# Two-block stack with gated convolution, feed-forward layers and dilated softmax attention

A Trainium2 kernel in Tile, and a series of changes to it. Each change is traced through the code, then its result is given.

The kernel runs a list of jobs: a job with loads fetches raw weights by DMA, splits them into a rounded high part on the scalar engine and a low remainder on the vector or GpSimd engine, and multiplies both parts on the tensor engine into PSUM. The input projections of the feed-forward and attention parts are gp_job calls, which form seven block products from KV["XO"], the tiles that gen_ops fills from XQ. Epilogues, attention units and gate multiplies are functions in the deque side_q, which is popped from the left between matmul steps; need(key) pops it until that key is in done. Tiles of one tag share that tag's slots, and a tile takes its slot at its first write, once an earlier holder has had its last access. Waits between engines are generated from the reads and writes of each tile.

## The inputs

The reference program's inputs, by name, type and shape:

~~~text
x: float32 [1, 1024, 1024]
meta_tokens: float32 [16, 1024]
pre_mix_norm: float32 [1, 1024]
w_in: float32 [1, 1024, 2560]
conv_a_w: float32 [1, 3, 512]
conv_b_w: float32 [1, 31, 512]
conv_b_bias: float32 [1, 512]
ln_b_gain: float32 [1, 512]
ln_b_bias: float32 [1, 512]
w_out: float32 [1, 1024, 1024]
post_mix_norm: float32 [1, 1024]
pre_ffn_norm: float32 [1, 1024]
w_gate: float32 [1, 1024, 2816]
w_up: float32 [1, 1024, 2816]
w_down: float32 [1, 2816, 1024]
post_ffn_norm: float32 [1, 1024]
mem_2: float32 [1, 256, 1024]
norm_g_2: float32 [1, 1024]
w_in_2: float32 [1, 1024, 3584]
w_out_2: float32 [1, 1024, 1024]
mem_norm_g_2: float32 [1, 1024]
w_mem_kv_2: float32 [1, 1024, 512]
diff_lambda_q1_2: float32 [0, 64]
diff_lambda_k1_2: float32 [0, 64]
diff_lambda_q2_2: float32 [0, 64]
diff_lambda_k2_2: float32 [0, 64]
diff_subln_g_2: float32 [0, 128]
final_norm_g_2: float32 [1024]
~~~

## The kernel

This version passes the check below. Parts that the changes do not touch are left out, as marked.

~~~python
from collections import deque
from contextlib import ExitStack
import numpy as np
import concourse.bass as bass
import concourse.tile as tile
from concourse import mybir
from concourse._compat import with_exitstack
F32 = mybir.dt.float32
F32R = mybir.dt.float32r
AF = mybir.ActivationFunctionType
OP = mybir.AluOpType
AX = mybir.AxisListType
PSUM = bass.MemoryType.PSUM
P = 128
D = 1024
T = 1024
H = 512
Q = 256
NK = 8
EXT = 1044
E3 = 348
LEAD = 20
GW = 1054
NFF = 22
NPAIR = NFF // 2
NPAGE = 6
RING = 8
DIL = (1, 4, 16)
NEG8 = -8.0e30
OFF = {0: (5, 13, 21, 29), 2: (5, 13, 21, 29)}
SC_CB, SC_CA, SC_CBIAS, SC_LNG, SC_LNB, SC_PRE, SC_MEMG, SC_END = 0, 124, 136, 140, 144, 148, 156, 164
class Slots:
    def __init__(self, pool, prefix, n, cols):
        self.pool, self.cols = pool, cols
        self.free_tags = deque(f"{prefix}{i}" for i in range(n))
        self.held = {}
    def get(self):
        if not self.free_tags: raise IndexError([v[1] for v in self.held.values()])
        tag = self.free_tags.popleft()
        t = self.pool.tile([P, self.cols], F32, name=tag)
        self.held[id(t)] = (t, tag)
        return t
    def put(self, *tiles):
        for t in tiles:
            _, tag = self.held.pop(id(t))
            self.free_tags.append(tag)
class Job:
    def __init__(self, loads, steps):
        self.loads, self.steps, self.raws = loads, steps, None
class Step:
    def __init__(self, preps, mm, post=None, side=1):
        self.preps, self.mm, self.post, self.side = preps, mm, post, side
class Pipe:
    def __init__(self, jobs, side):
        self.jobs, self.side = jobs, side
        self.flat = [(ji, s) for ji, j in enumerate(jobs) for s in j.steps]
    def load(self, ji):
        if ji < len(self.jobs) and self.jobs[ji].raws is None:
            self.jobs[ji].raws = [f() for f in self.jobs[ji].loads]
# ... lines 60 to 78 left out
class Meter:
    def __init__(self, eng, fixed, rate, lead=None):
        self.eng, self.fixed, self.rate, self.lead, self.t = eng, fixed, rate, lead, 0.0
    def cost(self, out):
        n = 1
        for d in out.shape[1:]:
            n *= d
        return self.fixed + self.rate * n
    def after(self, out):
        return max(self.t, self.lead.t if self.lead else 0.0) + self.cost(out)
    def __getattr__(self, name):
        f = getattr(self.eng, name)
# ... lines 91 to 101 left out
        return g
def r32(ap):
    return ap.bitcast(F32R)
def f32(ap):
    return ap.bitcast(F32)
def v4(ap, c):
    return ap.rearrange("p (k c) -> p k c", c=c)
@with_exitstack
def two_block_stack(ctx: ExitStack, tc: tile.TileContext, xT, xnat, w_in, scal, w_out, gains,
                    w_gate, w_up, w_down, memT, memnat, w_in2, w_out2, w_mk, w_mv, abias, ident_d, out):
    nc = tc.nc
    PE = Meter(nc.tensor, 0.0, 0.42)
    V = Meter(nc.vector, 69.0, 1.042, PE)
    G = Meter(nc.gpsimd, 147.0, 2.106, PE)
    def either(**k):
        (V if V.after(k["out"]) <= G.after(k["out"]) else G).tensor_tensor(**k)
    def pool(name, bufs, side="left"):
        cm = tc.tile_pool(name=name, bufs=bufs, side=side, reuse_waits="tile")
        return cm, cm.__enter__()
    def ppool(name, bufs):
        cm = tc.tile_pool(name=name, bufs=bufs, space=PSUM, reuse_waits="tile")
        return cm, cm.__enter__()
    def close(cm):
        cm.__exit__(None, None, None)
    sb = ctx.enter_context(tc.tile_pool(name="sb", bufs=1))
    st = ctx.enter_context(tc.tile_pool(name="st", bufs=1))
    sm = ctx.enter_context(tc.tile_pool(name="sm", bufs=4))
    ct = ctx.enter_context(tc.tile_pool(name="ct", bufs=1))
    dr = ctx.enter_context(tc.tile_pool(name="dr", bufs=1, space=bass.MemoryType.DRAM))
    h1_d = dr.tile([T, D], F32, name="h1_d")
    h2_d = dr.tile([T, D], F32, name="h2_d")
    key_d = dr.tile([6, P, 4, H], F32, name="key_d")
    val_d = dr.tile([6, P, 4, P], F32, name="val_d")
    stat_d = [dr.tile([H, 3, 8], F32, name=f"stat_d{c}") for c in range(2)]
    ra_cm, ra = pool("ra", 1, "right")
    rz_cm, rz = pool("rz", 1, "right")
    scl = rz.tile([P, SC_END], F32, name="scl")
    ident = sb.tile([P, P], F32, name="ident")
    eps6 = sb.tile([P, 1], F32, name="eps6")
    eps5 = sb.tile([P, 1], F32, name="eps5")
    XQ = sb.tile([P, 4, D], F32, name="XQ")
    km = sb.tile([P, 2, Q], F32, name="km")
    vm = sb.tile([P, 2, Q], F32, name="vm")
    nc.sync.dma_start(out=scl, in_=scal)
    V.memset(eps6, 1e-6)
    V.memset(eps5, 1e-5)
    def sc(base, i):
        return scl[:, base + i:base + i + 1]
    def load_raw(src, cols=None):
        def f():
            raw = st.tile([P, D], F32, name="raw", bufs=4)
            nc.sync.dma_start(out=raw if cols is None else v4(raw, cols), in_=src)
            return raw
        return f
    def split(src):
        hi = st.tile([P, H], F32R, name="wh", bufs=RING)
        lo = st.tile([P, H], F32R, name="wl", bufs=RING)
        nc.scalar.activation(out=hi, in_=src, func=AF.Copy)
        either(out=lo, in0=src, in1=f32(hi), op=OP.subtract)
        return hi, lo
    def split_part(i, a, n=H):
        return lambda raws: split(raws[i][:, a:a + n])
    def sumsq(src, ss, dump=None):
        if dump is None:
            dump = st.tile([P, D], F32, name="gt")[:, :src.shape[-1]]
        nc.scalar.activation(out=dump, in_=src, func=AF.Square, accum_out=ss)
    def rstd_of(ss, name, n=1):
        rs = sm.tile([P, n], F32, name=f"rs_{name}", bufs=4 if n == 1 else 1)
        nc.scalar.activation(out=rs, in_=ss, func=AF.Sqrt, scale=1.0 / D, bias=eps6)
        V.reciprocal(out=rs, in_=rs)
        return rs
    def load_gain(p_, i, name):
        g = p_.tile([P, D], F32, name=name)
        nc.sync.dma_start(out=g, in_=gains[i:i + 1, :].to_broadcast([P, D]))
        return g
    side_q = deque()
    done = set()
    def side():
        if side_q:
            side_q.popleft()()
    def mark(key):
        side_q.append(lambda: done.add(key))
    def need(key):
        while key is not None and key not in done:
            side_q.popleft()()
    x_cm, xp = pool("xp", 1)
    pg = Slots(ra, "pg", NPAGE, GW)
    Z = rz.tile([P, 4, T], F32, name="Z")
    YA1 = rz.tile([P, 4, H], F32, name="YA1")
    ones = rz.tile([P, P], F32, name="ones")
    V.memset(ones, 1.0 / 512.0)
    YA = [v4(XQ[:, 0:2].rearrange("p a b -> p (a b)"), H), YA1]
    X_H = xp.tile([P, NK, EXT], F32R, name="X_H")
    X_L = xp.tile([P, NK, EXT], F32R, name="X_L")
    ps1_cm, ps1 = ppool("ps1", 2)
    ps3_cm, ps3 = ppool("ps3", 2)
    def load_x(job):
        job.raws = [st.tile([P, D], F32, name="raw", bufs=4) for _ in range(2)]
        def weights_part(i, a, n):
            nc.sync.dma_start(out=job.raws[i][:, a:a + n], in_=w_in[16 - 4 * i, :, a:a + n])
        weights_part(0, 0, H)
        for k in range(NK):
            xr = pg.get()
            nc.sync.dma_start(out=xr[:, :EXT], in_=xT[:, k, :])
            nc.scalar.activation(out=X_H[:, k], in_=xr[:, :EXT], func=AF.Copy, scale=sc(SC_PRE, k))
            V.scalar_tensor_tensor(out=X_L[:, k], in0=xr[:, :EXT], scalar=sc(SC_PRE, k),
                                   in1=f32(X_H[:, k]), op0=OP.mult, op1=OP.subtract)
            pg.put(xr)
            if k == 2:
                weights_part(0, H, H)
        weights_part(1, 0, D)
    def row_squares():
        S["sg", 0], S["vv"] = pg.get(), pg.get()
        nc.sync.dma_start(out=ident, in_=ident_d)
        ss = sm.tile([P, 9], F32, name="ss9", bufs=1)
        for i in range(9):
            xr = pg.get()
            nc.sync.dma_start(out=xr[:, :D], in_=xnat[i * P:(i + 1) * P, :])
            sumsq(xr[:, :D], ss[:, i:i + 1], xr[:, :D])
            pg.put(xr)
        S["rs"] = rstd_of(ss, "in", 9)
    def make_R():
        rs = S["rs"]
        R = S["R"] = pg.get()
        for a, n in ((0, 4), (4, 4), (8, 1)):
            pt = ps1.tile([P, H], F32, name="p1")
# ... lines 228 to 233 left out
    def run_taps(n):
        for _ in range(min(n, len(taps))):
            taps.popleft()()
    def add_taps(pair, a, n, z2, last):
        part, off = {}, OFF[pair[0]]
        def tap(j, i):
# ... lines 240 to 246 left out
            elif i in off:
                for h in range(0, n, H):
                    t = st.tile([P, H], F32, name="S", bufs=3)
# ... lines 250 to 258 left out
        for i in range(31):
            for j in pair:
                taps.append(lambda j=j, i=i: tap(j, i))
    def e3(t, off=0):
        return v4(t[:, off:off + EXT], E3)
    def in_steps(ri, post, ext=True, early=None):
        box = {}
        def mm(h):
            def f(slots):
                if h == 0:
                    box["ps"] = ps3.tile([P, 3, H], F32, name="p3")
# ... lines 270 to 282 left out
    def gate_sig(sg):
        nc.scalar.activation(out=sg[:, :EXT], in_=sg[:, :EXT], func=AF.Sigmoid)
        either(out=sg[:, :EXT], in0=sg[:, :EXT], in1=S["R"][:, :EXT], op=OP.mult)
# ... lines 286 to 295 left out
    def new_g(j):
        g = GT[j] = pg.get()
        G.memset(g[:, 0:10], 0.0)
        return g
# ... lines 300 to 307 left out
    def post_val(j):
        def f(ps):
# ... lines 310 to 317 left out
            if j == 1:
                add_taps((0, 1), 0, T, lambda j: ct.tile([P, D], F32, name="su", bufs=2), True)
            if j == 3:
                for c in range(2):
                    box = {}
                    def z2(j, box=box):
                        if not box:
                            box["t"] = st.tile([P, D], F32, name="gt")
                        return box["t"][:, (j - 2) * H:(j - 1) * H]
# ... lines 327 to 329 left out
        def f(ps):
            cs = S["cs"] = pg.get()
            nc.scalar.activation(out=e3(cs), in_=ps, func=AF.Copy)
            either(out=cs[:, :EXT], in0=cs[:, :EXT], in1=S["R"][:, :EXT], op=OP.mult)
# ... lines 334 to 347 left out
    def post_b(j):
        def f(ps):
            for c in range(2):
                V.tensor_tensor(out=YA[c][:, j], in0=ps[:, c], in1=C3[j][:, c * H:(c + 1) * H], op=OP.mult)
        return f
# ... lines 353 to 356 left out
    def mem_first():
        mem_prep()
        mem_half(0)
    def job_ch(j):
        return Job([load_raw(w_in[4 + j]), load_raw(w_in[8 + j])],
                   in_steps(0, post_c(j)) + in_steps(1, post_h(j), early=mem_first if j == 3 else None))
    def job_b(j):
        return Job([load_raw(w_in[j])], in_steps(0, post_b(j), False))
    jobs += [job_ch(0), job_ch(1), job_b(0), job_ch(2), job_b(1), job_ch(3), job_b(2), job_b(3)]
    KV = {}
    PS = {}
# ... lines 368 to 378 left out
    def open_xo():
        close(KV["t1_cm"])
        KV["xo_cm"], xo = pool("xo", 1)
        KV["xo"] = xo
        KV["XO"] = [(xo.tile([P, 4, Q], F32R, name=f"xoh{i}"), xo.tile([P, 4, Q], F32R, name=f"xol{i}")) for i in range(7)]
    def mbank():
        return PS["m"].tile([P, H], F32, name="m")
    def obank():
        return PS["o"].tile([P, H], F32, name="o")
    def mem_prep():
        ssm = sm.tile([P, 2], F32, name="ssm", bufs=1)
        for i in range(2):
            raw = ct.tile([P, D], F32, name="su", bufs=2)
# ... lines 392 to 394 left out
    def mem_half(h):
        pp = pg if h == 0 else KV["t1"]
        mp, lp = pp.get(), pp.get()
        raw = ct.tile([P, D], F32, name="su", bufs=2)
# ... lines 399 to 406 left out
    def kv_post_k(m):
        rmb = KV["rmb"]
        V.tensor_tensor(out=km[:, m], in0=KV["k"][m][:, :Q], in1=rmb[:, :Q], op=OP.mult)
# ... lines 410 to 437 left out
        def post_k(m):
            return (lambda: kv_post_k(m)) if h == 1 else None
        def post_v():
            for t in range(2):
                nc.scalar.activation(out=vm[:, t], in_=KV["v"][t][:, :Q], func=AF.Copy, scale=KV["rs"][:, t:t + 1])
# ... lines 443 to 447 left out
    LNS = {}
    def channel_sum(parts):
        a, b = (st.tile([P, H], F32, name="S", bufs=3) for _ in range(2))
# ... lines 451 to 454 left out
    def ln1(c):
# ... lines 456 to 460 left out
        for h in range(2):
            sq = ct.tile([P, 2, H], F32, name="su", bufs=2)
            nc.scalar.activation(out=sq, in_=zc[:, 2 * h:2 * h + 2], func=AF.Square)
            LNS["sq"] += [sq[:, 0], sq[:, 1]]
    def ln2(c):
        a, ps, pt = channel_sum(LNS["sq"]), mbank(), mbank()
        rs = sm.tile([P, 4], F32, name="rs_ln", bufs=1)
# ... lines 468 to 478 left out
        def __init__(self, srcs, get, put):
            self.todo, self.get, self.put, self.live = deque(srcs), get, put, deque()
# ... lines 481 to 487 left out
        def take(self):
            while len(self.live) < 2 and self.todo:
                self.prep()
            return self.live[0][1:]
        def drop(self):
            self.put(self.live.popleft()[0])
# ... lines 494 to 513 left out
    EPI = {(0, 0): (4, (0, 1, 3, 4, 7)), (0, 1): (5, (0, 1, 3, 4, 8)), (1, 0): (6, (0, 1, 3, 4, 9)), (1, 1): (3, (0, 1, 2, 3, 5))}
    def epilogue(c, mixes, get_res, gp, gn, res_src, spill, bank, sp, offs, done=None):
        state = [dict() for _ in range(4)]
        def a(t):
            s = state[t]
            s["ss"] = sm.tile([P, 2], F32, name="ss", bufs=6)
# ... lines 520 to 533 left out
        def e(t):
            s = state[t]
            V.scalar_tensor_tensor(out=mixes[t], in0=s["res"], scalar=s["rs"], in1=gn, op0=OP.mult, op1=OP.mult)
            s["put"]()
# ... lines 538 to 553 left out
    def gen_ops():
        b11, b12, b21, b22 = (XQ[:, i] for i in range(4))
        box = {}
        def flat(t):
            return t.rearrange("p k c -> p (k c)")
        def put(i, src):
            hi, lo = KV["XO"][i]
            nc.scalar.activation(out=flat(hi), in_=src, func=AF.Copy)
            either(out=flat(lo), in0=src, in1=f32(flat(hi)), op=OP.subtract)
        def sub(o, a, b):
            either(out=o, in0=a, in1=b, op=OP.subtract)
        def f0():
            box["g"] = st.tile([P, D], F32, name="gt")
            put(0, b11)
            sub(b12, b12, b11)
        def f1():
            sub(box["g"], b22, b12)
            put(1, box["g"])
        def f2():
            sub(b11, box["g"], b11)
            put(2, b11)
        def f3():
            put(3, b12)
        def f4():
            sub(box["g"], b21, box["g"])
            put(4, b21)
        def f5():
            put(5, box["g"])
        def f6():
            put(6, b22)
        return [f0, f1, f2, f3, f4, f5, f6]
    def gp_job(src0, src1, sink, side=1, after=None):
        S_ = {}
        def s_tile():
            return st.tile([P, H], F32, name="S", bufs=3)
        def p0(r):
            return split(r[0][:, :H])
# ... lines 591 to 596 left out
        def p2(r):
            S_[3] = s_tile()
            either(out=S_[3], in0=r[0][:, :H], in1=r[1][:, :H], op=OP.subtract)
            return split(S_[3])
        def p3(r):
            return split(S_[1])
        def p4(r):
            return split(r[0][:, H:])
        def p5(r):
            return split(r[1][:, H:])
        def p6(r):
            S_[4] = s_tile()
            either(out=S_[4], in0=r[0][:, H:], in1=S_[2], op=OP.subtract)
            return split(S_[4])
        B = {}
# ... lines 612 to 620 left out
        C = {}
        def add(name, i, other):
            C[name] = KV["mx"].tile([P, Q], F32, name=name)
            V.tensor_tensor(out=C[name], in0=B[i], in1=C[other], op=OP.add)
        def q0():
            sink.begin()
            C["cp"] = KV["mx"].tile([P, Q], F32, name="cp")
            nc.scalar.activation(out=C["cp"], in_=B[0], func=AF.Copy)
        def q1():
            add("u2", 1, "cp")
        def q2():
            add("u3", 2, "u2")
        def q3():
            V.tensor_tensor(out=C["u2"], in0=B[3], in1=C["u2"], op=OP.add)
            sink.add(1, 1, B[3], C["u3"])
        def q4():
            sink.add(0, 0, B[4], C["cp"])
        def q5():
            sink.add(1, 0, B[5], C["u3"])
        def q6():
            sink.add(0, 1, B[6], C["u2"])
            sink.end()
        def post(i, q):
            return lambda: (q(), after()[i]() if after else None)
# ... lines 645 to 647 left out
    FF = {}
    def cols(h):
        return slice(h * Q, (h + 1) * Q)
    class Gate:
        def begin(self):
            self.t = ct.tile([P, 2, H], F32, name="su", bufs=2)
        def add(self, m, h, a, b):
            V.tensor_tensor(out=self.t[:, m, cols(h)], in0=a, in1=b, op=OP.add)
            if (m, h) in ((1, 0), (0, 1)):
                nc.scalar.activation(out=self.t[:, m], in_=self.t[:, m], func=AF.Silu)
        def end(self):
            pass
    class Up:
        def __init__(self, gate, box):
            self.gate, self.box = gate, box
        def begin(self):
            self.t = ct.tile([P, 2, H], F32, name="su", bufs=2)
        def add(self, m, h, a, b):
            V.tensor_tensor(out=self.t[:, m, cols(h)], in0=a, in1=b, op=OP.add)
            if (m, h) in ((1, 0), (0, 1)):
                (either if m else V.tensor_tensor)(out=self.t[:, m], in0=self.t[:, m], in1=self.gate.t[:, m], op=OP.mult)
        def end(self):
            ph = FF["p"].tile([P, 2, H], F32R, name="ph", bufs=2)
            pl = FF["p"].tile([P, 2, H], F32R, name="pl", bufs=2)
            self.box["p"] = (ph, pl)
            def part(m):
                nc.scalar.activation(out=ph[:, m], in_=self.t[:, m], func=AF.Copy)
                either(out=pl[:, m], in0=self.t[:, m], in1=f32(ph[:, m]), op=OP.subtract)
            FF["pend"] = [lambda: part(0), lambda: part(1)]
            if self.box["first"]:
                pend()
                pend()
    def pend():
        if FF["pend"]:
            FF["pend"].pop()()
    def down_job(i, box, first, side=1):
# ... lines 684 to 705 left out
        return Job([load_raw(w_down[2 * i]), load_raw(w_down[2 * i + 1])], steps)
    def action(fn):
        return Job([], [Step([], lambda slots: fn(), None, 0)])
    def y_src(c, k):
        return lambda: YA[c][:, k] if k < 4 else Z[:, k - 4, c * H:(c + 1) * H]
    ych1 = YChain([y_src(c, k) for c in range(2) for dh in range(2) for k in range(NK)], pg.get, pg.put)
    MIX = {0: [None] * 4, 1: [None] * 4}
    SLOT = {0: lambda: KV["t1"], 1: lambda: pg}
# ... lines 714 to 722 left out
        def get_page():
            r = sl.get()
            return r[:, :D], lambda: sl.put(r)
        def done():
            sl.put(*MIX[c])
        side_q.extend(epilogue(c, [m[:, :D] for m in MIX[c]], get_page, *KV["g"],
                               lambda t: xnat[LEAD + t * P:LEAD + (t + 1) * P, :], h1_d, mbank, *EPI[0, c], done))
    def rmb_make():
        KV["rmb"] = mb = KV["t1"].get()
        pt = mbank()
        for i in range(2):
            PE.transpose(out=pt[:, i * P:(i + 1) * P], in_=KV["rs"][:, i:i + 1].to_broadcast([P, P]), identity=ident)
        nc.scalar.activation(out=mb[:, :Q], in_=pt[:, :Q], func=AF.Copy)
    def taps_left(n):
        return lambda: run_taps(n)
    def level():
        V.t = G.t = PE.t
    def flush_taps_to(n):
        return lambda: (run_taps(max(0, len(taps) - n)), level())
    jobs.append(action(end_in))
    jobs.append(action(flush_taps_to(62)))
    jobs.append(action(rmb_make))
    jobs.append(kv_job(0))
    jobs.append(action(lambda: (KV["memput"](), mem_half(1))))
    jobs.append(action(lambda: ln1(0)))
    jobs.append(kv_job(1))
    jobs.append(action(lambda: (KV["memput"](), ln2(0))))
    def out1(c, dh, ks, box, side=1):
        return out_job(w_out, ych1, dh, ks, box, obank, take_mix(c, dh), side)
    def drain():
        while side_q:
            side_q.popleft()()
    box = {}
    jobs.append(out1(0, 0, range(0, 4), box))
    jobs.append(action(lambda: side_q.extend([taps_left(8)] * 8)))
    jobs.append(out1(0, 0, range(4, 8), box))
    box = {}
    jobs.append(out1(0, 1, range(0, 4), box))
    jobs.append(action(flush_taps_to(0)))
    jobs.append(out1(0, 1, range(4, 6), box))
    jobs.append(action(lambda: ln1(1)))
    jobs.append(out1(0, 1, range(6, 8), box))
    jobs.append(action(lambda: start_epi1(0)))
    jobs.append(action(lambda: side_q.extend([open_xo] + gen_ops())))
    box = {}
    jobs.append(out1(1, 0, range(0, 2), box, 2))
    jobs.append(action(lambda: ln2(1)))
    jobs.append(out1(1, 0, range(2, 4), box, 2))
    jobs.append(out1(1, 0, range(4, 8), box, 2))
# ... lines 772 to 779 left out
    def open_acc():
        drain()
        FF["g"] = (load_gain(KV["mx"], 2, "gA"), load_gain(KV["mx"], 3, "gB"))
        FF["pages"] = [pg.get() for _ in range(4)]
        FF["acc"] = [a[:, :D] for a in FF["pages"]]
    def get_res2():
        r = pg.get()
        return r[:, :D], lambda: pg.put(r)
    def start_epi2(c):
        side_q.extend(epilogue(c, FF["acc"], get_res2, *FF["g"], lambda t: h1_d[t * P:(t + 1) * P, :], h2_d, obank, *EPI[1, c]))
    jobs.append(action(open_ff))
    def once(fn):
        box = []
        def f():
            if not box:
                box.append(fn())
            return box[0]
        return f
    for c in range(2):
        boxes = [dict(first=i == 0) for i in range(NPAIR)]
        for i in range(NPAIR):
# ... lines 801 to 804 left out
            if c == 0 and i == 1:
                jobs.append(action(open_acc))
            if i > 0:
                jobs.append(down_job(i - 1, boxes[i - 1], i == 1))
        jobs.append(down_job(NPAIR - 1, boxes[NPAIR - 1], False))
        jobs.append(action(lambda c=c: (drain(), start_epi2(c))))
    IN = {}
    OV = {}
    def open_in2():
# ... lines 814 to 816 left out
        IN["Q"] = [ia.tile([P, 2, H], F32R, name=f"Q{i}") for i in range(2)]
    def open_in2b():
        drain()
        pg.put(*FF["pages"])
        close(ra_cm)
        close(PS["o_cm"])
        PS["a_cm"], PS["a"] = ppool("psa", 1)
        IN["b_cm"], ib = pool("ib", 1, "right")
        IN["b"] = ib
        IN["K"] = [[ib.tile([P, 2, H], F32R, name="K0"), ib.tile([P, 2, H], F32R, name="Kl0")],
                   [ib.tile([P, 2, H], F32R, name="K1"), None]]
        zero_lo(IN["K"][0][1])
        open_k1()
        IN["OT0"] = ib.tile([P, 8, H], F32, name="OT0")
        OV[0] = IN["OT0"]
        OV[1] = XQ.rearrange("p a (b c) -> p (a b) c", c=H)
    units = {}
    def tok_perm(ap, dil, h):
        n = H // dil
        v = ap.rearrange("p (r u) -> p r u", r=dil)
        return v[:, :, h * n // 2:(h + 1) * n // 2]
    def nat_perm(ap, dil):
        return ap.rearrange("p (u r) -> p r u", r=dil)
    su_last = deque([None, None])
    def su_tile(key):
        need(su_last.popleft())
        su_last.append(key)
        return ct.tile([P, 2, H], F32, name="su", bufs=2)
    HEAD = (slice(0, 64), slice(64, P))
    def split_q(dst, src):
        for h in range(2):
            r, o = HEAD[h], HEAD[1 - h]
            nc.scalar.activation(out=dst[r, h], in_=src[r], func=AF.Copy)
            V.tensor_tensor(out=dst[o, h], in0=src[r], in1=f32(dst[r, h]), op=OP.subtract)
    def zero_lo(k):
        for h in range(2):
            for a in range(0, H, P):
                nc.scalar.activation(out=k[HEAD[1 - h], h, a:a + P], in_=ident[HEAD[1 - h]], func=AF.Copy, scale=0.0)
    def open_k1():
        kl = IN["K"][1][1] = v4(st.tile([P, D], F32R, name="gt"), H)
        zero_lo(kl)
    def split_k(k, kl, src, n):
        for h in range(2):
            r, o = HEAD[h], HEAD[1 - h]
            nc.scalar.activation(out=k[r, h, :n], in_=src[r], func=AF.Copy)
            nc.scalar.activation(out=k[o, h, :n], in_=src[r], func=AF.Copy)
            either(out=kl[r, h, :n], in0=src[r], in1=f32(k[r, h, :n]), op=OP.subtract)
    class QK:
        def __init__(self, c, p):
            self.c, self.p, self.dil = c, p, DIL[p // 2]
        def begin(self):
            self.t = su_tile(("qk", self.c, self.p))
        def add(self, m, h, a, b):
            V.tensor_tensor(out=tok_perm(self.t[:, m], self.dil, h), in0=nat_perm(a, self.dil), in1=nat_perm(b, self.dil), op=OP.add)
        def end(self):
            p, c = self.p, self.c
            need(("u", c, p - 2) if p > 1 else ("m", c, p))
            k, q = IN["K"][p % 2], IN["Q"][p % 2]
            split_k(*k, self.t[:, 1], H)
            split_q(q, self.t[:, 0])
            done.add(("qk", c, p))
            if c == 0:
                a = 0 if p >= 2 else 3 * P
                for i in range(2):
                    nc.sync.dma_start(out=key_d[p, :, 2 * i:2 * i + 2, a:], in_=f32(k[i][:, :, a:]))
            units[(c, p)] = q, k
    class QM:
        def __init__(self, c):
            self.c = c
        def begin(self):
            self.t = su_tile(("qm", self.c))
        def add(self, m, h, a, b):
            V.tensor_tensor(out=self.t[:, m, cols(h)], in0=a, in1=b, op=OP.add)
        def end(self):
            IN["qm"] = self.t
    class VV:
        def __init__(self, c, p):
            self.c, self.p, self.dil = c, p, DIL[p // 2]
        def begin(self):
            self.t = su_tile(("vv", self.c, self.p))
        def add(self, m, h, a, b):
            V.tensor_tensor(out=tok_perm(self.t[:, m], self.dil, h), in0=nat_perm(a, self.dil), in1=nat_perm(b, self.dil), op=OP.add)
        def end(self):
            pass
    def v_turn(c, vv, m):
        p = vv.p + m
        v = IN["a"].tile([P, 4, P], F32, name="Vc", bufs=2)
        pt = PS["a"].tile([P, 4, P], F32, name="pt")
        for i in range(4):
            PE.transpose(out=pt[:, i], in_=vv.t[:, m, i * P:(i + 1) * P], identity=ident)
        nc.scalar.activation(out=v, in_=pt, func=AF.Copy)
        if c == 0:
            a = 0 if p >= 2 else 3
            nc.sync.dma_start(out=val_d[p, :, a:], in_=v[:, a:])
        IN[("V", c, p)] = v
    STAT = {}
    def open_stats(c):
        for g in range(4):
            STAT[(c, g)] = sb.tile([P, 4, 4, 2], F32, name=f"st{g}")
    def softmax_tiles(c, slot, q, keys_of, vals_of, bias_of, g, h0):
        o_box = {}
        tl = [dict() for _ in range(4)]
        def A(t):
            stat = STAT[(c, g)]
            s_ps = PS["a"].tile([P, 2, Q], F32, name="s")
            a = IN["a"].tile([P, 2, Q], F32, name="sp", bufs=2)
            tl[t]["a"] = a
            keys = keys_of(t)
            lo = Q - sum(n for _, _, n in keys)
            for h in range(2):
                off = lo
                for (kh, kl), k0, n in keys:
                    o, ts = s_ps[:, h, off:off + n], slice(t * P, (t + 1) * P)
                    PE.matmul(o, q[:, h, ts], kh[:, h, k0:k0 + n], start=True, stop=False)
                    PE.matmul(o, q[:, h, ts], kl[:, h, k0:k0 + n], start=False, stop=True)
                    off += n
            if bias_of is None:
                mx = sm.tile([P, 2], F32, name="mx")
                V.tensor_reduce(out=mx, in_=s_ps, axis=AX.X, op=OP.max)
                V.tensor_scalar(out=stat[:, t, h0:h0 + 2, 0], in0=mx, scalar1=-0.125, scalar2=None, op0=OP.mult)
                for h in range(2):
                    nc.scalar.activation(out=a[:, h], in_=s_ps[:, h], func=AF.Exp, scale=0.125, bias=stat[:, t, h0 + h, 0:1],
                                         accum_out=stat[:, t, h0 + h, 1:2])
                return
            for h in range(2):
                nm = stat[:, t, h0 + h, 0:1]
                V.tensor_tensor_reduce(out=a[:, h, lo:], in0=s_ps[:, h, lo:], in1=bias_of(h)[:, lo:], scale=-0.125,
                                               scalar=0.0, op0=OP.add, op1=OP.min, accum_out=nm)
                nc.scalar.activation(out=a[:, h, lo:], in_=a[:, h, lo:], func=AF.Exp, scale=-1.0, bias=nm,
                                     accum_out=stat[:, t, h0 + h, 1:2])
        def B(t):
            n = sum(n for _, _, n in keys_of(t)) // P
            a = tl[t]["a"]
            pt = PS["a"].tile([P, 2, 2, P], F32, name="pt")
            for h in range(2):
                for i in range(2 - n, 2):
                    PE.transpose(out=pt[:, h, i], in_=a[:, h, i * P:(i + 1) * P], identity=ident)
            b = tl[t]["b"] = IN["a"].tile([P, 2, 2, P], F32, name="pb", bufs=2)
            nc.scalar.activation(out=b[:, :, 2 - n:], in_=pt[:, :, 2 - n:], func=AF.Copy)
        def C(t):
            if t == 0:
                o_box["o"] = PS["a"].tile([P, H], F32, name="oo", bufs=2)
            o = o_box["o"]
            b = tl[t]["b"]
            vals = vals_of(t)
            for i, vap in enumerate(vals):
                ii = i + 2 - len(vals)
                for h in range(2):
                    PE.matmul(o[64 * h:64 * h + 64, t * P:(t + 1) * P], vap[:, 64 * h:64 * h + 64], b[:, h, ii],
                                     start=i == 0, stop=i == len(vals) - 1)
            if t == 3:
                dst = OV[c][:, slot]
                dil = DIL[slot // 2] if slot < 6 else 1
                if dil == 1:
                    V.tensor_copy(out=dst, in_=o)
                else:
                    V.tensor_copy(out=nat_perm(dst, dil), in_=o.rearrange("p (r u) -> p r u", r=dil))
        fs = []
        for s in range(6):
            if s < 4:
                fs.append(lambda t=s: A(t))
            if 0 <= s - 1 < 4:
                fs.append(lambda t=s - 1: B(t))
            if 0 <= s - 2 < 4:
                fs.append(lambda t=s - 2: C(t))
        return fs
    def mem_unit(c, m):
        def first():
            if c == 1:
                need(("u", 0, 4 + m))
            split_q(IN["Q"][m], IN["qm"][:, m])
            k = IN["K"][m]
            split_k(*k, km[:, m], Q)
            units[(c, 6 + m)] = k
            if m == 1:
                done.add(("qm", c))
        return [first] + softmax_tiles(c, 6 + m, IN["Q"][m], lambda t: [(units[(c, 6 + m)], 0, Q)],
                                       lambda t: [vm[:, i, m * P:(m + 1) * P] for i in range(2)],
                                       None, 3, 2 * m) + [lambda: done.add(("m", c, m))]
    def pair_unit(c, p):
        g = p // 2
        q, k = units[(c, p)]
        box = {}
        def load():
            box["b"] = IN["a"].tile([P, 2, Q], F32, name="ab", bufs=1)
            nc.sync.dma_start(out=box["b"], in_=abias[:, p])
            if c == 1:
                a, v0 = (0, 0) if g else (3 * P, 3)
                kh, kl = (v4(KV["mx"].tile([P, D], F32R, name=n), H) for n in ("gA", "gB"))
                v = IN["b"].tile([P, 4, P], F32, name="Vp", bufs=1)
                nc.gpsimd.dma_start(out=kh[:, :, a:], in_=key_d[p, :, 0:2, a:])
                nc.gpsimd.dma_start(out=kl[:, :, a:], in_=key_d[p, :, 2:4, a:])
                nc.sync.dma_start(out=v[:, v0:], in_=val_d[p, :, v0:])
                box["k"], box["v"] = (kh, kl), v
        def keys_of(t):
            if g == 0 and t > 0:
                return [(k, (t - 1) * P, Q)]
            own = (k, t * P, P)
            return [(box["k"], (t if g else 3) * P, P), own] if c == 1 else [own]
        def vals_of(t):
            v = IN[("V", c, p)]
            own = v[:, t]
            if g == 0 and t > 0:
                return [v[:, t - 1], own]
            return [box["v"][:, t if g else 3], own] if c == 1 else [own]
        fs = [load] + softmax_tiles(c, p, q, keys_of, vals_of, lambda h: box["b"][:, h], g, 2 * (p % 2))
        if p % 2 == 1:
            fs.append(lambda: store_stats(c, g))
        fs.append(lambda: done.add(("u", c, p)))
        return fs
    def store_stats(c, g):
        dst = stat_d[c][:, g, :]
        src = STAT[(c, g)].rearrange("p t h s -> p t (h s)")
        if g == 0:
            nc.sync.dma_start(out=dst.rearrange("(t p) x -> p t x", p=P), in_=src)
        elif g == 1:
            nc.sync.dma_start(out=dst.rearrange("(p r) x -> p r x", r=4), in_=src)
        else:
            d16 = dst.rearrange("(u i q) x -> q u i x", i=4, q=4)
            for q in range(4):
                nc.sync.dma_start(out=d16[q], in_=src[32 * q:32 * q + 32])
    FW = {}
    def weights(c):
        nat = sm.tile([P, 4, 3, 4, 2], F32, name="nat", bufs=1)
        fw = FW[c] = sm.tile([P, 4, 4, 4], F32, name="fw", bufs=1)
        nM = sm.tile([P, 4, 4], F32, name="nM", bufs=1)
        def ld():
            nc.sync.dma_start(out=nat, in_=stat_d[c].rearrange("(t p) g (h s) -> p t g h s", p=P, s=2))
        def w1():
            V.tensor_tensor(out=nM, in0=nat[:, :, 0, :, 0], in1=nat[:, :, 1, :, 0], op=OP.min)
            V.tensor_tensor(out=nM, in0=nM, in1=nat[:, :, 2, :, 0], op=OP.min)
            for g in range(3):
                V.tensor_tensor(out=fw[:, :, g], in0=nM, in1=nat[:, :, g, :, 0], op=OP.subtract)
            nc.scalar.activation(out=fw[:, :, 0:3], in_=fw[:, :, 0:3], func=AF.Exp)
        def w2():
            for g in range(3):
# ... lines 1053 to 1059 left out
        def b1(i):
            fb = FW[(c, i)] = IN["a"].tile([P, 4, 2, 64], F32, name="sp", bufs=2)
            nc.scalar.activation(out=fb, in_=fw[:, :, i // 2, 2 * (i % 2):2 * (i % 2) + 2].unsqueeze(3).to_broadcast([P, 4, 2, 64]), func=AF.Copy)
        def b2(i):
            fb = FW.pop((c, i))
            pt = PS["a"].tile([P, 4, P], F32, name="pt")
            for t in range(4):
                PE.transpose(out=pt[:, t], in_=fb[:, t].rearrange("p h c -> p (h c)"), identity=ident)
            o = OV[c][:, i]
            V.tensor_tensor(out=v4(o, P), in0=v4(o, P), in1=pt, op=OP.mult)
        fs = [ld] + [lambda: None] * 4 + [w1, lambda: None, w2, lambda: b1(0), lambda: b1(1)]
        for i in range(8):
            fs.append(lambda i=i: b2(i))
            if i + 2 < 8:
                fs.append(lambda i=i: b1(i + 2))
        return fs
    class GateY(Gate):
        def __init__(self, c, i):
            self.c, self.i = c, i
        def begin(self):
            need(("u", self.c, 5))
            self.t = su_tile(("gy", self.c, self.i))
        def end(self):
            super().end()
            for m in range(2):
                o = OV[self.c][:, self.i + m]
                t = self.t
                side_q.append(lambda o=o, m=m, t=t: either(out=o, in0=o, in1=t[:, m], op=OP.mult))
            mark(("gy", self.c, self.i))
    jobs.append(action(open_in2))
    for c in range(2):
        def wsrc(i):
            return w_in2[i]
        def qk(p, c=c):
            return gp_job(w_in2[p], w_in2[6 + p], QK(c, p))
        def push(fn):
            return action(lambda: side_q.extend(fn()))
        vv = [VV(c, 2 * g) for g in range(3)]
        def vgp(g, c=c):
            return gp_job(w_in2[12 + 2 * g], w_in2[13 + 2 * g], vv[g])
        def turn(g, c=c, vv=vv):
            return push(lambda: [lambda: v_turn(c, vv[g], 0), lambda: v_turn(c, vv[g], 1),
                                 lambda: done.add(("vv", c, vv[g].p))])
        jobs.append(gp_job(w_in2[18], w_in2[19], QM(c)))
        jobs.append(vgp(0))
        jobs.append(action(open_k1 if c else open_in2b))
        side_first = lambda c=c: side_q.append(lambda: open_stats(c))
        jobs.append(action(side_first))
        jobs.append(push(lambda c=c: mem_unit(c, 0)))
        jobs.append(push(lambda c=c: mem_unit(c, 1)))
        jobs.append(turn(0))
        for g in range(3):
# ... lines 1112 to 1121 left out
    OUT = {}
    def xtile(tag):
        return KV["xo"].tile([P, D], F32, name=tag)
    class YKeep:
        def __init__(self):
            self.t = {}
        def prep(self, c, k):
            if (c, k) in self.t or k >= NK:
                return
            pgt = xtile(f"xoh{k}" if k < 4 else f"xol{k - 4}")
            yh, yl = r32(pgt[:, 0:H]), r32(pgt[:, H:2 * H])
            src = OV[c][:, k]
            nc.scalar.activation(out=yh, in_=src, func=AF.Copy)
            either(out=yl, in0=src, in1=f32(yh), op=OP.subtract)
            self.t[c, k] = (yh, yl)
    yk = YKeep()
    class YUse:
        def __init__(self, c, dh, k0):
            self.c, self.dh, self.k = c, dh, k0
        def take(self):
            yk.prep(self.c, self.k)
            yk.prep(self.c, self.k + 1)
            return yk.t[self.c, self.k]
        def drop(self):
            if self.c == 0 and self.dh == 1 and self.k >= 4:
                yk.prep(1, self.k - 4)
            self.k += 1
    def open_out():
        IN["gf"] = xtile("xoh4")
        nc.sync.dma_start(out=IN["gf"], in_=gains[4:5, :].to_broadcast([P, D]))
    def load_res(c):
        OUT["res"] = [xtile(f"xo{x}{i}") for x, i in (("h", 5), ("h", 6), ("l", 5), ("l", 6))]
        OUT["ss"] = [sm.tile([P, 2], F32, name="ss", bufs=6) for _ in range(4)]
        for t in range(4):
            tt = 4 * c + t
            nc.sync.dma_start(out=OUT["res"][t], in_=h2_d[tt * P:(tt + 1) * P, :])
    def take_out(dh, t, bank):
        r = OUT["res"][t][:, dh * H:(dh + 1) * H]
        V.tensor_tensor(out=r, in0=bank, in1=r, op=OP.add)
        sumsq(r, OUT["ss"][t][:, dh:dh + 1])
    def norm_out(c, t, ahead=False):
        r, ss = OUT["res"][t], OUT["ss"][t]
        V.tensor_tensor(out=ss[:, 0:1], in0=ss[:, 0:1], in1=ss[:, 1:2], op=OP.add)
        rs = rstd_of(ss[:, 0:1], "a")
        tt = 4 * c + t
        if ahead:
            nc.scalar.activation(out=r[:, :H], in_=r[:, :H], func=AF.Copy, scale=rs)
            V.scalar_tensor_tensor(out=r[:, H:], in0=r[:, H:], scalar=rs, in1=IN["gf"][:, H:], op0=OP.mult, op1=OP.mult)
            for h in range(2):
                nc.sync.dma_start(out=out[tt * P:(tt + 1) * P, h * H:(h + 1) * H], in_=r[:, h * H:(h + 1) * H])
            return
        V.scalar_tensor_tensor(out=r, in0=r, scalar=rs, in1=IN["gf"], op0=OP.mult, op1=OP.mult)
        nc.sync.dma_start(out=out[tt * P:(tt + 1) * P, :], in_=r)
    def finish_out(c, dh):
        def f(banks):
# ... lines 1177 to 1182 left out
    def out2(c, dh, ks, box, bank, side=1):
        return out_job(w_out2, YUse(c, dh, ks[0]), dh, ks, box, bank, finish_out(c, dh), side)
    def last_job(box):
        def mm(t):
            def f(slots):
                if t == 0:
                    box["w"] = slots
                    for r in OUT["res"]:
                        either(out=r[:, :H], in0=r[:, :H], in1=IN["gf"][:, :H], op=OP.mult)
                for k in range(4, 8):
                    yk.prep(1, k)
                    yh, yl = yk.t[1, k]
                    wh, wl = box["w"][k - 4]
                    ts = slice(t * P, (t + 1) * P)
                    for n, (a, b) in enumerate(((yh, wh), (yh, wl), (yl, wh))):
                        PE.matmul(box["ps"][t], a[:, ts], b, start=False, stop=k == NK - 1 and n == 2)
                take_out(1, t, box["ps"][t])
                norm_out(1, t, True)
            return f
        loads = [load_raw(w_out2[k:k + 2, :, H:D].rearrange("k p c -> p k c"), H) for k in (4, 6)]
        preps = [split_part(i // 2, (i % 2) * H) for i in range(4)]
        return Job(loads, [Step(preps if t == 0 else [], mm(t)) for t in range(4)])
    def swap_banks():
        drain()
        close(PS["a_cm"])
        PS["o_cm"], PS["o"] = ppool("pso2", 4)
# ... lines 1209 to 1247 left out
def _lay(inputs):
    a = {n: np.asarray(v) for n, v in inputs.items()}
    def mt(w, n):
        return np.ascontiguousarray(w.reshape(NK, P, n, P).transpose(2, 1, 0, 3)).reshape(n, P, NK * P)
    def cols(v, n):
        return v.reshape(n, P).T
    ext = np.concatenate([np.zeros((4, D), np.float32), a["meta_tokens"], a["x"][0], np.zeros((9 * P - EXT, D), np.float32)], 0)
    L = {}
# ... lines 1256 to 1284 left out
def kernel(**inputs):
# ... lines 1286 to 1289 left out
    for name, a in _lay(inputs).items():
        a = np.ascontiguousarray(a)
        arrays[f"in_{name}"] = a
        args.append(nc.dram_tensor(f"in_{name}", a.shape, mybir.dt.from_np(a.dtype), kind="ExternalInput").ap())
    o = nc.dram_tensor("out_0", (T, D), F32, kind="ExternalOutput").ap()
# ... lines 1295 to 1299 left out
~~~

## The check

Each version is built for the chip and then run in the instruction-level simulator with its race detector on. The run must end, and the outputs must be finite and agree with the reference within bounds. A version can fail by a data race (a PSUM bank conflict among them), a semaphore race, a deadlock, NaN or inf, wrong values, a read of memory that it has not written, or a refusal by the build. The simulator fills memory that was never written with NaN and refuses most reads of bytes that still belong to an earlier tile. Tile gives a tile its slot at its first write; tiles of one tag take their slots in the order in which the code first writes them, while other ready work may be reordered; a deadlock over slots is found when the kernel is built.

## Change 1, to the kernel above

~~~diff
--- before.py
+++ after.py
@@ -955,7 +955,7 @@
             nc.scalar.activation(out=b[:, :, 2 - n:], in_=pt[:, :, 2 - n:], func=AF.Copy)
         def C(t):
             if t == 0:
-                o_box["o"] = PS["a"].tile([P, H], F32, name="oo", bufs=2)
+                o_box["o"] = PS["a"].tile([P, H], F32, name="oo", bufs=1)
             o = o_box["o"]
             b = tl[t]["b"]
             vals = vals_of(t)
@@ -975,10 +975,10 @@
         for s in range(6):
             if s < 4:
                 fs.append(lambda t=s: A(t))
+            if 0 <= s - 2 < 4:
+                fs.append(lambda t=s - 2: C(t))
             if 0 <= s - 1 < 4:
                 fs.append(lambda t=s - 1: B(t))
-            if 0 <= s - 2 < 4:
-                fs.append(lambda t=s - 2: C(t))
         return fs
     def mem_unit(c, m):
         def first():
~~~

The change gives the PSUM tag "oo" one buffer instead of two, and in each step of softmax_tiles queues C(s - 2) ahead of B(s - 1). Two things are to be checked: whether every C(t) reads a "pb" tile that B(t) has already filled, and whether a unit's first matmul into "oo" comes only after the previous unit's copy out of it at t == 3.

The loop over `s` now lists A(0); A(1), B(0); A(2), C(0), B(1); A(3), C(1), B(2); C(2), B(3); C(3). B(t) stands in step t + 1 and C(t) in step t + 2, so `tl[t]["b"]` is assigned and its copy issued one step before C(t) reads it. B fills planes `2 - n:`. One 256-column key piece or two 128-column pieces give n = 2, a single own piece gives 1, and `vals_of` returns as many entries, so `ii` names only filled planes. B(t + 1) follows C(t), so two "pb" slots suffice.

`o_box` belongs to one call of softmax_tiles. C(0) takes "oo", C(0) to C(3) write it, and C(3) ends with `V.tensor_copy` in either branch. mem_unit and pair_unit each return one list in which only store_stats and the done mark can follow C(3), and `side_q` is emptied by `popleft`. The next unit's first matmul into "oo" takes the slot after that copy. The copy depends only on matmuls issued earlier and on nothing of the next unit, so one slot closes no circle.

Verdict: it passes the check.

Result: the version passed the check.

## Change 2, to the kernel above

~~~diff
--- before.py
+++ after.py
@@ -1077,7 +1077,6 @@
         def __init__(self, c, i):
             self.c, self.i = c, i
         def begin(self):
-            need(("u", self.c, 5))
             self.t = su_tile(("gy", self.c, self.i))
         def end(self):
             super().end()
~~~

The change removes need(("u", self.c, 5)) from GateY.begin, so that only su_tile makes the gate wait for queued work before it takes its "su" tile. Two things are to be checked: whether the key that su_tile pops covers every read of the "su" slot being taken over, and whether the queued multiplies into OV[self.c] follow all pair_unit and weights writes to those slots.

`su_last` holds two keys, and each `su_tile` call pops one and appends one. The popped key is that of the tile two takes back. QK.end adds its key after `split_k` and `split_q`; ("qm", c) is added with m == 1, after both `split_q` reads; the "vv" key follows both v_turn calls; `mark` puts the "gy" key behind both multiplies. Every read of a slot is therefore issued before its key is in `done`.

GateY.end appends the multiplies to `side_q`, which is popped from the left. The removed call could pop only queued entries and would raise on an empty deque. The kernel passes with it, so pair_unit(c, 5) is queued or run before begin, ahead of the multiplies. QK.end has required ("m", c, 0), ("m", c, 1) and units 0 to 3, and unit 5's `store_stats` needs unit 4's statistics. All copies into OV[c] thus come first. The b2 writes of `weights` are in-place products on the same slots, and a product may be taken in either order.

Verdict: it passes the check.

Result: the version passed the check.

## Change 3, on top of change 2

~~~diff
--- before.py
+++ after.py
@@ -823,10 +823,10 @@
         PS["a_cm"], PS["a"] = ppool("psa", 1)
         IN["b_cm"], ib = pool("ib", 1, "right")
         IN["b"] = ib
-        IN["K"] = [[ib.tile([P, 2, H], F32R, name="K0"), ib.tile([P, 2, H], F32R, name="Kl0")],
-                   [ib.tile([P, 2, H], F32R, name="K1"), None]]
-        zero_lo(IN["K"][0][1])
-        open_k1()
+        IN["K"] = [(ib.tile([P, 2, H], F32R, name=f"K{i}"),
+                    v4(st.tile([P, D], F32R, name="gt"), H) if i else ib.tile([P, 2, H], F32R, name="Kl0")) for i in range(2)]
+        for _, kl in IN["K"]:
+            zero_lo(kl)
         IN["OT0"] = ib.tile([P, 8, H], F32, name="OT0")
         OV[0] = IN["OT0"]
         OV[1] = XQ.rearrange("p a (b c) -> p (a b) c", c=H)
@@ -1101,7 +1101,8 @@
                                  lambda: done.add(("vv", c, vv[g].p))])
         jobs.append(gp_job(w_in2[18], w_in2[19], QM(c)))
         jobs.append(vgp(0))
-        jobs.append(action(open_k1 if c else open_in2b))
+        if c == 0:
+            jobs.append(action(open_in2b))
         side_first = lambda c=c: side_q.append(lambda: open_stats(c))
         jobs.append(action(side_first))
         jobs.append(push(lambda c=c: mem_unit(c, 0)))
~~~

The change builds both key pairs of IN["K"] as tuples in open_in2b, zeroes each low tile there once, and drops the open_k1 action of the second half. Two things are to be checked: whether the "gt" tile in IN["K"][1] keeps its slot until its last read with c == 1, and whether the rows cleared by zero_lo stay zero through every split_k.

`st` is opened with bufs=1 and the tag "gt" has one slot. open_in2b now puts IN["K"][1][1] there. Its accesses run into the second half: mem_unit(1, 1) writes it through split_k, A(t) multiplies it, and QK(1, 1), QK(1, 3) and QK(1, 5) write it again.

The printed attention calls give gp_job only weights and a sink, and both halves pass the same `w_in2` slices. The halves differ through KV["XO"], which `gen_ops` fills, so it must be filled again for c == 1. There f0 takes a new "gt" tile and f1 first writes it with `sub(box["g"], b22, b12)`. That write waits for the single slot, held by the key tile. The key tile is released after its matmuls with c == 1. Those need `IN["qm"]`, which QM(1) builds from KV["XO"], and `put(1, box["g"])` fills part of that only after the waiting write. The circle is closed.

zero_lo clears rows HEAD[1 - h] of plane h, and split_k writes `kl` only on HEAD[h], so the zero rows would hold. The build stops on the "gt" slot.

Verdict: it deadlocks.

Result: the version deadlocked.

~~~text
DeadlockException: Deadlock detected!
Tile xoh4_17894 (needed by I-17895, InstDMACopy from kernel.py::1151) is waiting for a slot of tag 'xoh4' (without tag= or offset=, a tile's tag is its name) of pool 'xo' (bufs=1); all of that tag's slots are held by xoh4_3100.
Tile xoh5_17896 (needed by I-17904, InstDMACopy from kernel.py::1157) is waiting for a slot of tag 'xoh5' (without tag= or offset=, a tile's tag is its name) of pool 'xo' (bufs=1); all of that tag's slots are held by xoh5_3102.
Tile xoh6_17897 (needed by I-17905, InstDMACopy from kernel.py::1157) is waiting for a slot of tag 'xoh6' (without tag= or offset=, a tile's tag is its name) of pool 'xo' (bufs=1); all of that tag's slots are held by xoh6_3104.
[cut]
~~~

## Change 4, on top of change 1

~~~diff
--- before.py
+++ after.py
@@ -130,7 +130,7 @@
     dr = ctx.enter_context(tc.tile_pool(name="dr", bufs=1, space=bass.MemoryType.DRAM))
     h1_d = dr.tile([T, D], F32, name="h1_d")
     h2_d = dr.tile([T, D], F32, name="h2_d")
-    key_d = dr.tile([6, P, 4, H], F32, name="key_d")
+    key_d = dr.tile([6, P, 3, H], F32, name="key_d")
     val_d = dr.tile([6, P, 4, P], F32, name="val_d")
     stat_d = [dr.tile([H, 3, 8], F32, name=f"stat_d{c}") for c in range(2)]
     ra_cm, ra = pool("ra", 1, "right")
@@ -823,10 +823,6 @@
         PS["a_cm"], PS["a"] = ppool("psa", 1)
         IN["b_cm"], ib = pool("ib", 1, "right")
         IN["b"] = ib
-        IN["K"] = [[ib.tile([P, 2, H], F32R, name="K0"), ib.tile([P, 2, H], F32R, name="Kl0")],
-                   [ib.tile([P, 2, H], F32R, name="K1"), None]]
-        zero_lo(IN["K"][0][1])
-        open_k1()
         IN["OT0"] = ib.tile([P, 8, H], F32, name="OT0")
         OV[0] = IN["OT0"]
         OV[1] = XQ.rearrange("p a (b c) -> p (a b) c", c=H)
@@ -848,19 +844,14 @@
             r, o = HEAD[h], HEAD[1 - h]
             nc.scalar.activation(out=dst[r, h], in_=src[r], func=AF.Copy)
             V.tensor_tensor(out=dst[o, h], in0=src[r], in1=f32(dst[r, h]), op=OP.subtract)
-    def zero_lo(k):
-        for h in range(2):
-            for a in range(0, H, P):
-                nc.scalar.activation(out=k[HEAD[1 - h], h, a:a + P], in_=ident[HEAD[1 - h]], func=AF.Copy, scale=0.0)
-    def open_k1():
-        kl = IN["K"][1][1] = v4(st.tile([P, D], F32R, name="gt"), H)
-        zero_lo(kl)
-    def split_k(k, kl, src, n):
+    def split_k(src, n):
+        k = IN["b"].tile([P, 3, H], F32R, name="Kc", bufs=2)
         for h in range(2):
             r, o = HEAD[h], HEAD[1 - h]
             nc.scalar.activation(out=k[r, h, :n], in_=src[r], func=AF.Copy)
             nc.scalar.activation(out=k[o, h, :n], in_=src[r], func=AF.Copy)
-            either(out=kl[r, h, :n], in0=src[r], in1=f32(k[r, h, :n]), op=OP.subtract)
+            either(out=k[r, 2, :n], in0=src[r], in1=f32(k[r, h, :n]), op=OP.subtract)
+        return k
     class QK:
         def __init__(self, c, p):
             self.c, self.p, self.dil = c, p, DIL[p // 2]
@@ -871,15 +862,13 @@
         def end(self):
             p, c = self.p, self.c
             need(("u", c, p - 2) if p > 1 else ("m", c, p))
-            k, q = IN["K"][p % 2], IN["Q"][p % 2]
-            split_k(*k, self.t[:, 1], H)
+            k, q = split_k(self.t[:, 1], H), IN["Q"][p % 2]
             split_q(q, self.t[:, 0])
             done.add(("qk", c, p))
             if c == 0:
                 a = 0 if p >= 2 else 3 * P
-                for i in range(2):
-                    nc.sync.dma_start(out=key_d[p, :, 2 * i:2 * i + 2, a:], in_=f32(k[i][:, :, a:]))
-            units[(c, p)] = q, k
+                nc.sync.dma_start(out=key_d[p, :, :, a:], in_=f32(k[:, :, a:]))
+            units[(c, p)] = q, (k[:, 0:2], k[:, 2])
     class QM:
         def __init__(self, c):
             self.c = c
@@ -928,7 +917,7 @@
                 for (kh, kl), k0, n in keys:
                     o, ts = s_ps[:, h, off:off + n], slice(t * P, (t + 1) * P)
                     PE.matmul(o, q[:, h, ts], kh[:, h, k0:k0 + n], start=True, stop=False)
-                    PE.matmul(o, q[:, h, ts], kl[:, h, k0:k0 + n], start=False, stop=True)
+                    PE.matmul(o, q[HEAD[h], h, ts], kl[HEAD[h], k0:k0 + n], start=False, stop=True)
                     off += n
             if bias_of is None:
                 mx = sm.tile([P, 2], F32, name="mx")
@@ -951,7 +940,7 @@
             for h in range(2):
                 for i in range(2 - n, 2):
                     PE.transpose(out=pt[:, h, i], in_=a[:, h, i * P:(i + 1) * P], identity=ident)
-            b = tl[t]["b"] = IN["a"].tile([P, 2, 2, P], F32, name="pb", bufs=2)
+            b = tl[t]["b"] = IN["a"].tile([P, 2, 2, P], F32, name="pb", bufs=1)
             nc.scalar.activation(out=b[:, :, 2 - n:], in_=pt[:, :, 2 - n:], func=AF.Copy)
         def C(t):
             if t == 0:
@@ -985,9 +974,8 @@
             if c == 1:
                 need(("u", 0, 4 + m))
             split_q(IN["Q"][m], IN["qm"][:, m])
-            k = IN["K"][m]
-            split_k(*k, km[:, m], Q)
-            units[(c, 6 + m)] = k
+            k = split_k(km[:, m], Q)
+            units[(c, 6 + m)] = k[:, 0:2], k[:, 2]
             if m == 1:
                 done.add(("qm", c))
         return [first] + softmax_tiles(c, 6 + m, IN["Q"][m], lambda t: [(units[(c, 6 + m)], 0, Q)],
@@ -1002,12 +990,13 @@
             nc.sync.dma_start(out=box["b"], in_=abias[:, p])
             if c == 1:
                 a, v0 = (0, 0) if g else (3 * P, 3)
-                kh, kl = (v4(KV["mx"].tile([P, D], F32R, name=n), H) for n in ("gA", "gB"))
+                kh = v4(KV["mx"].tile([P, D], F32, name=("gA", "gB")[p % 2]), H)
+                kl = IN["b"].tile([P, H], F32, name="KLp", bufs=1)
                 v = IN["b"].tile([P, 4, P], F32, name="Vp", bufs=1)
-                nc.gpsimd.dma_start(out=kh[:, :, a:], in_=key_d[p, :, 0:2, a:])
-                nc.gpsimd.dma_start(out=kl[:, :, a:], in_=key_d[p, :, 2:4, a:])
+                nc.sync.dma_start(out=kh[:, :, a:], in_=key_d[p, :, 0:2, a:])
+                nc.sync.dma_start(out=kl[:, a:], in_=key_d[p, :, 2, a:])
                 nc.sync.dma_start(out=v[:, v0:], in_=val_d[p, :, v0:])
-                box["k"], box["v"] = (kh, kl), v
+                box["k"], box["v"] = (r32(kh), r32(kl)), v
         def keys_of(t):
             if g == 0 and t > 0:
                 return [(k, (t - 1) * P, Q)]
@@ -1077,7 +1066,6 @@
         def __init__(self, c, i):
             self.c, self.i = c, i
         def begin(self):
-            need(("u", self.c, 5))
             self.t = su_tile(("gy", self.c, self.i))
         def end(self):
             super().end()
@@ -1102,7 +1090,8 @@
                                  lambda: done.add(("vv", c, vv[g].p))])
         jobs.append(gp_job(w_in2[18], w_in2[19], QM(c)))
         jobs.append(vgp(0))
-        jobs.append(action(open_k1 if c else open_in2b))
+        if c == 0:
+            jobs.append(action(open_in2b))
         side_first = lambda c=c: side_q.append(lambda: open_stats(c))
         jobs.append(action(side_first))
         jobs.append(push(lambda c=c: mem_unit(c, 0)))
~~~

The change gives each unit a three-plane "Kc" key tile with a packed low plane multiplied over HEAD[h] rows, reloads keys on nc.sync, makes "pb" single-buffered and drops GateY's need. Two things are to be checked: whether the HEAD[h] matmul, on reloaded keys too, yields each head's full low term, and whether every "Kc", "KLp" and "pb" slot is rewritten only after its former holder's last read.

split_q puts head h's high part on rows HEAD[h] of plane h, and `k[r, 2, :n]` holds the low key part on the same rows. The 64-row matmul therefore adds the whole product of high query and low key. Reloading copies F32 planes 0:2 into `kh` and plane 2 into `kl`, unchanged.

"Kc" has two slots, taken for m = 0, 1 and then p = 0 to 5; each take that has a former holder follows a `need` for the unit two takes back. "KLp" is loaded behind the previous unit's matmuls, and B(t + 1) follows C(t), so one "pb" suffices.

What decides is the bank. "s" is 2 * 256 * 4 = 2048 bytes per partition, one bank. In A(0) of mem_unit(0, 0) the low matmul of h == 0 reads SBUF partitions 0-63, that of h == 1 partitions 64-127: two row tiles, both writing that bank on all 128 partitions. The Trainium skill's PSUM page says different row tiles must not access one bank at once and leaves the ordering to software. A full-height matmul stands between them, but no wait is generated between two matmuls that write one tile, and both writes are such matmuls. The two writes race.

Verdict: it fails with a data race.

Result: the version failed with a data race.

~~~text
PsumBankConflict: PSUM bank conflict (core 0): PE WRITE(s_12320) and the earlier PE WRITE(s_12320) both use PSUM bank 4, partitions 0-31, and nothing orders them: the earlier instruction is PE instruction #6974 and engine PE is only synchronized with PE instructions through #6960. PSUM collision: two Tensor Engine matmuls from different row tiles (stationary operands at SBUF partitions 0 and 64, tiling mode 64x128) write the same PSUM bank quadrant (partitions 0-127 and 0-127) without ordering. The PE array runs different row tiles of one tiling mode concurrently; on trn2 this is NRT error 1004 (PSUM_COLLISION) at 4 or more fp32 columns per matmul and silently wrong sums at 1-2 columns. Order the two with a semaphore wait, or put them on different banks. (neuron-cc's scheduler fences such pairs, in a pass concourse does not run; Tile serializes the accesses to each PSUM bank.)
[cut]
~~~

## Change 5, on top of change 2

~~~diff
--- before.py
+++ after.py
@@ -823,10 +823,10 @@
         PS["a_cm"], PS["a"] = ppool("psa", 1)
         IN["b_cm"], ib = pool("ib", 1, "right")
         IN["b"] = ib
-        IN["K"] = [[ib.tile([P, 2, H], F32R, name="K0"), ib.tile([P, 2, H], F32R, name="Kl0")],
-                   [ib.tile([P, 2, H], F32R, name="K1"), None]]
-        zero_lo(IN["K"][0][1])
-        open_k1()
+        IN["K"] = [(ib.tile([P, 2, H], F32R, name=f"K{i}"),
+                    v4(st.tile([P, D], F32R, name="gt"), H) if i else ib.tile([P, 2, H], F32R, name="Kl0")) for i in range(2)]
+        for _, kl in IN["K"]:
+            zero_lo(kl)
         IN["OT0"] = ib.tile([P, 8, H], F32, name="OT0")
         OV[0] = IN["OT0"]
         OV[1] = XQ.rearrange("p a (b c) -> p (a b) c", c=H)
@@ -852,9 +852,6 @@
         for h in range(2):
             for a in range(0, H, P):
                 nc.scalar.activation(out=k[HEAD[1 - h], h, a:a + P], in_=ident[HEAD[1 - h]], func=AF.Copy, scale=0.0)
-    def open_k1():
-        kl = IN["K"][1][1] = v4(st.tile([P, D], F32R, name="gt"), H)
-        zero_lo(kl)
     def split_k(k, kl, src, n):
         for h in range(2):
             r, o = HEAD[h], HEAD[1 - h]
@@ -1101,7 +1098,8 @@
                                  lambda: done.add(("vv", c, vv[g].p))])
         jobs.append(gp_job(w_in2[18], w_in2[19], QM(c)))
         jobs.append(vgp(0))
-        jobs.append(action(open_k1 if c else open_in2b))
+        if c == 0:
+            jobs.append(action(open_in2b))
         side_first = lambda c=c: side_q.append(lambda: open_stats(c))
         jobs.append(action(side_first))
         jobs.append(push(lambda c=c: mem_unit(c, 0)))
~~~

The change creates both pairs of IN["K"] as tuples in open_in2b, clears their low tiles once there, and deletes open_k1 with its call for c == 1. Two things are to be checked: whether the zero rows of both low tiles survive every split_k of both halves, and whether no other "gt" tile of st is first written before the last read of IN["K"][1][1].

zero_lo writes rows HEAD[1 - h] of plane h in each low tile. split_k writes `kl[r, h, :n]` with r = HEAD[h] only, for n = Q and n = H alike. The two row sets are disjoint, so one clearing would serve both halves.

The low tile of IN["K"][1] is a "gt" tile of `st`, where bufs=1 gives one slot. It is now accessed in both halves: QK(1, 1).end, for instance, writes it from `self.t[:, 1]`. That source comes from a gp_job, whose arguments are a sink and weights that are equal for both halves; the second half's data can enter only through KV["XO"], which `gen_ops` must refill.

In that refill f0 creates another "gt" tile, and `sub(box["g"], b22, b12)` in f1 is its first write. It needs the slot that the key tile holds. The key tile gives it up only after the split_k writes and the matmuls of c == 1. The matmuls wait for projections from KV["XO"], whose entry 1 is filled by `put(1, box["g"])`, behind f1's blocked write. One slot is wanted on both sides, so the build finds a deadlock.

Verdict: it deadlocks.

Result: the version deadlocked.

~~~text
DeadlockException: Deadlock detected!
Tile xoh4_17894 (needed by I-17895, InstDMACopy from kernel.py::1148) is waiting for a slot of tag 'xoh4' (without tag= or offset=, a tile's tag is its name) of pool 'xo' (bufs=1); all of that tag's slots are held by xoh4_3100.
Tile xoh5_17896 (needed by I-17904, InstDMACopy from kernel.py::1154) is waiting for a slot of tag 'xoh5' (without tag= or offset=, a tile's tag is its name) of pool 'xo' (bufs=1); all of that tag's slots are held by xoh5_3102.
Tile xoh6_17897 (needed by I-17905, InstDMACopy from kernel.py::1154) is waiting for a slot of tag 'xoh6' (without tag= or offset=, a tile's tag is its name) of pool 'xo' (bufs=1); all of that tag's slots are held by xoh6_3104.
[cut]
~~~
